# A change to a kernel

A Trainium2 kernel in raw Bass. Each change is traced through the code before it is run; then its result is given, and at the end why.

## The inputs

From the reference program:

~~~python
D_MODEL = 1024
BATCH = 1
SEQ = 1024
DEPTH = 1
DEC_BATCH = 8
DEC_SEQ = 4
PAST_LEN = 8192
PAGE_SIZE = 128
MIX_WIDTH = D_MODEL
POOL_WIDTH = MIX_WIDTH // 2
CONV_WIDTH = MIX_WIDTH - POOL_WIDTH
POOL_WINDOWS = (2, 4, 8, 16)
N_POOL_GROUPS = len(POOL_WINDOWS)
POOL_GROUP = POOL_WIDTH // N_POOL_GROUPS
POOL_STATE = max(POOL_WINDOWS) - 1
CONV_KERNEL = 31
CONV_STATE = CONV_KERNEL - 1
N_IN = POOL_WIDTH + 2 * CONV_WIDTH
PEER_HEADS = 8
PEER_KEY_DIM = 256
PEER_HALF = PEER_KEY_DIM // 2
N_KEYS = 128
N_EXPERTS = N_KEYS * N_KEYS
PEER_TOPK = 16
PEER_BLOCK = 128
N_MOD = 6
EPS = 1e-6
kernel_name = 'hybrid_pool_conformer_peer_adaln_step'
_drawn_inputs = setup_inputs
def setup_inputs(seed: int = 0) -> dict:
    key = jax.random.key(seed)
    ks = jax.random.split(key, 24)
    f32 = jnp.float32
    nrm = lambda k, shp, s: (jax.random.normal(k, shp, f32) * s).astype(f32)
    D = D_MODEL
    return {
        'x_prompt': nrm(ks[0], (BATCH, SEQ, D), 1.0),
        'x_sample': nrm(ks[1], (DEC_BATCH, DEC_SEQ, D), 1.0),
        'state_pool': nrm(ks[2], (DEPTH, DEC_BATCH, POOL_STATE, POOL_WIDTH), 1.0),
        'state_conv': nrm(ks[3], (DEPTH, DEC_BATCH, CONV_STATE, CONV_WIDTH), 0.5),
        'c_prompt': nrm(ks[4], (BATCH, D), 1.0),
        'c_sample': nrm(ks[5], (DEC_BATCH, D), 1.0),
        'w_ada': nrm(ks[6], (DEPTH, D, N_MOD * D), 0.5 * D ** -0.5),
        'b_ada': nrm(ks[7], (DEPTH, N_MOD * D), 0.02),
        'g_norm1': 1.0 + nrm(ks[8], (DEPTH, D), 0.05),
        'g_norm2': 1.0 + nrm(ks[9], (DEPTH, D), 0.05),
        'w_in': nrm(ks[10], (DEPTH, D, N_IN), D ** -0.5),
        'b_in': nrm(ks[11], (DEPTH, N_IN), 0.02),
        'w_pool': nrm(ks[12], (DEPTH, N_POOL_GROUPS, POOL_GROUP, POOL_GROUP), POOL_GROUP ** -0.5),
        'pool_scale': 1.0 + nrm(ks[13], (DEPTH, POOL_WIDTH), 0.1),
        'conv_w': nrm(ks[14], (DEPTH, CONV_KERNEL, 1, CONV_WIDTH), CONV_KERNEL ** -0.5),
        'conv_b': nrm(ks[15], (DEPTH, CONV_WIDTH), 0.02),
        'ln_g': 1.0 + nrm(ks[16], (DEPTH, CONV_WIDTH), 0.05),
        'ln_b': nrm(ks[17], (DEPTH, CONV_WIDTH), 0.02),
        'w_out': nrm(ks[18], (DEPTH, MIX_WIDTH, D), MIX_WIDTH ** -0.5),
        'b_out': nrm(ks[19], (DEPTH, D), 0.02),
        'w_query': nrm(ks[20], (DEPTH, D, PEER_HEADS * PEER_KEY_DIM), D ** -0.5),
        'sub_keys': nrm(ks[21], (DEPTH, PEER_HEADS, 2, N_KEYS, PEER_HALF), PEER_HALF ** -0.5),
        'u_table': nrm(ks[22], (DEPTH, N_EXPERTS, D), D ** -0.5),
        'v_table': nrm(ks[23], (DEPTH, N_EXPERTS, D), PEER_HEADS ** -0.5),
        'g_final': 1.0 + nrm(jax.random.fold_in(key, 99), (D,), 0.05),
    }
def setup_inputs(seed=0):
    import zlib
    import numpy as np
    out = dict(_drawn_inputs(seed))
    spreads = {}
    factors = {'g_norm2': 4.178,
     'b_in': 2.816,
     'pool_scale': 2.735,
     'conv_b': 8.0,
     'ln_g': 6.482,
     'ln_b': 21.447,
     'b_out': 6.887}
    for name, (base, spread) in spreads.items():
        noise = np.random.default_rng([zlib.crc32(name.encode()), seed]).standard_normal(out[name].shape)
        drawn = base * np.exp(spread * noise) if base else spread * noise
        out[name] = __import__('jax').numpy.asarray(drawn.astype(out[name].dtype))
    for name, factor in factors.items():
        out[name] = (out[name] * factor).astype(out[name].dtype)
    return out
~~~

## The kernel

This version passes the check below. Parts that the changes do not touch are left out, as marked.

~~~python
from contextlib import ExitStack
import concourse.bass as bass
from concourse import mybir
F32 = mybir.dt.float32
U32 = mybir.dt.uint32
ALU = mybir.AluOpType
ACT = mybir.ActivationFunctionType
AX = mybir.AxisListType.X
P = 128
D = 1024
KC = D // P
T = 1024
NB = T // P
NS = 8
TS = 4
S = NS * TS
# ... lines 17 to 20 left out
PS = 15
CK = 31
CS = CK - 1
GW = G * P
EPS = 1e-6
H = 8
K = 16
NKEY = 128
# ... lines 29 to 38 stand in the diff
LAST = NB - 1
SB = NB
GROUPS = [[0, 1], [2, 3, 4], [5, 6, 7, SB]]
# ... lines 42 to 48 stand in the diff
HK = KC // 2
def group_tiles(g):
    out = [("in", g, m, h) for m in range(3) for h in range(2)]
    out += [("out", g, n, i, h) for n in range(len(PASSES[g])) for i in range(2) for h in range(2)]
    return out + [("q", g, q, h) for q in range(PARTS) for h in range(2)]
# ... lines 54 to 64 left out
NTH = [sum(1 for j in range(i) if PLACE[j] == PLACE[i]) for i in range(len(TILES))]
# ... lines 66 to 68 left out
def rows(b):
    return P if b < NB else S
SCORES = [(0, 0), (1, 0), (2, 0), (0, 1), (1, 1), (2, 1), (3, 0), (3, 1)]
SCORES += [(part, b) for bs in GROUPS[1:] for part in range(PARTS) for b in bs]
SCORE_NO = {x: i for i, x in enumerate(SCORES)}
TOPS = [(part, b) for b in range(NB + 1) for part in range(PARTS)]
TOP_NO = {x: i for i, x in enumerate(TOPS)}
def query_steps(g):
    out = []
    for part in range(PARTS):
# ... lines 79 to 82 left out
        out.append(("s", part, bs[-1]))
# ... lines 84 to 86 left out
def top_steps(todo):
    out = []
    for i, x in enumerate(todo):
# ... lines 90 to 99 stand in the diff
    for i, b in enumerate(bs):
        out += [("xn", b)] + ([("gap", 2)] if i else []) + [("x", a) for a in bs[i - 1:i]]
    out += [("gap", 1), ("x", bs[-1])]
    out += [("gap", 2)] if SB in bs else []
# ... lines 104 to 106 left out
    out += [("mean", g), ("gap", 4 if g == 1 else 1), ("centre", g), ("gap", 1), ("square", g), ("gap", 1), ("var", g), ("gap", 1), ("silu", g), ("gap", 1)]
    for n, bl in enumerate(PASSES[g]):
        out += [("out", b, n, i, h) for i in range(2) for h in range(2) for b in bl]
        for b in bl:
            out += [("gap", 1 if b != SB else 3), ("add", b)]
        for b in bl:
            if b != SB:
                out += [("gap", 1), ("norm", b)]
        out += [("gap", 2)] + [("turn2", b) for b in bl if b != SB]
        if SB in bl:
            out += [("gap", 3), ("norm", SB), ("gap", 2), ("turn2", SB)]
# ... lines 118 to 120 left out
def lay_out():
    slots = [[] for _ in range((NB + 1) * NCH)]
    load = [0] * len(slots)
    scored = {}
    def cost(i):
        if i[0] in COST_BLOCK:
            return COST_BLOCK[i[0]] * sum(rows(b) for b in GROUPS[i[1]]) / P
        return COST.get(i[0], 0) / (2 if i[0] == "q" and i[2] == SB else 1)
    def fill(items, at, room):
        last = at
        for i in items:
            if i[0] == "gap":
                at = max(at, last + i[1])
# ... lines 134 to 140 stand in the diff
            last = at
            if i[0] == "s":
                scored["last"], scored[i[1:]] = at, at + 1
                for h in range(2):
                    slots[at + h].append(("best", *i[1:], h))
        return at
    def spread(items, s0, s1):
        n = sum(1 for i in items if i[0] == "top")
        at, last = float(s0), s0
        for i in items:
            if i[0] == "gap":
                at = max(at, last + i[1])
                continue
            if i[0] == "top" and i[3] == first_piece(i[2]) and i[1:3] in scored:
                at = max(at, scored[i[1:3]] + 1)
            last = int(at)
            slots[last].append(i)
            if i[0] == "top":
# ... lines 159 to 165 stand in the diff
            steps += [("state_out", s) for s in range(4)]
        at = fill(steps, at, ROOM[g])
    spread(top_steps([(part, 0) for part in range(1, PARTS)]), 0, 18)
    slots[5] += [("exp", 0, 0), ("nrm", 0, 0)]
    last = 0
    for b in range(1, NB + 1):
        last = spread(top_steps([(part, b) for part in range(PARTS)]), max(last, 24 + 30 * (b - 1)), min(24 + 30 * b, NB * NCH - 3))
    return slots
def build(nc, x_prompt, x_sample, state_pool, state_conv, c_prompt, c_sample, w_ada, b_ada, g_norm1, g_norm2,
# ... lines 175 to 178 left out
    mod_dram = nc.dram_tensor("mod_scratch", [12, P, P], F32, kind="Internal").ap()
    with ExitStack() as ctx:
        def sb(name, shape, dt=F32):
            return ctx.enter_context(nc.sbuf_tensor(name, shape, dt))
        def sem(name):
            return ctx.enter_context(nc.semaphore(name))
        ps = [ctx.enter_context(nc.psum_tensor(f"bank{i}", [P, HALF], F32)) for i in range(8)]
# ... lines 186 to 188 left out
        ident = sb("ident", [P, P])
# ... lines 190 to 216 left out
        BX = PS - 1
# ... lines 218 to 251 left out
        gate = sb("gate", [P, RING, H, K])
        eidf = sb("eidf", [P, 3, H * K])
        eid = sb("eid", [P, RING, H * K], U32)
        eids = sb("eids", [P, PK], U32)
        eidt = sb("eidt", [P, RING, P], U32)
        dot = sb("dot", [P, 2, H * K])
        act_w = sb("act_w", [P, H * K])
        actt = sb("actt", [P, P])
        XB, XW = 24, 280
        s_two = dring[:, :, :].rearrange("p (i a) k -> p i a k", i=2)
        act_x = sb("act_x", [P, 2, 4, XW])
# ... lines 263 to 300 left out
        c_in, par_in, wp_in, key_in, bada_in, g2_in, gfin_in = (
            sem(n) for n in ("c_in", "par_in", "wp_in", "key_in", "bada_in", "g2_in", "gfin_in"))
        w_at = [sem(f"w_at{i}") for i in range(len(places))]
        xr_in = [sem(f"xr_in{i}") for i in range(2)]
        bout0_in, gt1_in, mod2_in = (sem(n) for n in ("bout0_in", "gt1_in", "mod2_in"))
        bout_in, gt1s_in, mod2s_in, gt2_in, h2_in, y_in = (
            sem(n) for n in ("bout_in", "gt1s_in", "mod2s_in", "gt2_in", "h2_in", "y_in"))
        u_in = [sem(f"u_in{i}") for i in range(NU)]
        v_in = [sem(f"v_in{i}") for i in range(NV)]
        mod_stored = [sem(f"mod_stored{i}") for i in range(2)]
        mod_last = sem("mod_last")
        x1_stored = [sem(f"x1_stored{i}") for i in range(2)]
        h2_stored = [sem(f"h2_stored{i}") for i in range(2)]
        st_stored, y_stored = sem("st_stored"), sem("y_stored")
        const_ready, csil_ready, ct_ps, ct_ready, par_ps, par_ready, key_ps, key_ready, wp_ready = (
            sem(n) for n in ("const_ready", "csil_ready", "ct_ps", "ct_ready", "par_ps", "par_ready", "key_ps", "key_ready", "wp_ready"))
        mod_ps, mod_taken, modt_ps, modt_ready = (sem(n) for n in ("mod_ps", "mod_taken", "modt_ps", "modt_ready"))
        bada_zero, x_zero = sem("bada_zero"), sem("x_zero")
        xss, xstd, xn_ready, xt_ps, xt_taken, xs_ready = (
            sem(n) for n in ("xss", "xstd", "xn_ready", "xt_ps", "xt_taken", "xs_ready"))
        proj_ps, sig_ready, glu_done, hp_ready = (sem(n) for n in ("proj_ps", "sig_ready", "glu_done", "hp_ready"))
        diag_ready, diag_used, conv_taken, box_ready, pool_ps, pool_taken, head_ready = (
            sem(n) for n in ("diag_ready", "diag_used", "conv_taken", "box_ready", "pool_ps", "pool_taken", "head_ready"))
        mean_ps, xc_ready, sq_ready, var_ps, lnstd_ready, yn_ready, cm_ready = (
            sem(n) for n in ("mean_ps", "xc_ready", "sq_ready", "var_ps", "lnstd_ready", "yn_ready", "cm_ready"))
        zs_ps, zs_ready, new_ready, st_ps, st_ready = (sem(n) for n in ("zs_ps", "zs_ready", "new_ready", "st_ps", "st_ready"))
        mix_ps, x1_ready, ss_done, std_done, h2_ready, h2_ps, h2t_ready = (
# ... lines 328 to 340 stand in the diff
        def best(part, b):
            if b < 2:
                return sv[:, :, :], si[:, :, :]
            q = TOP_MEM[b]
            m = tops[:, part] if q == 4 else s_mem[:, q].rearrange("p a m -> p (a m)").rearrange("p (r v k) -> p r v k", r=PARTS, v=2)[:, part]
            return m[:, 0].rearrange("p (a k) -> p a k", a=4), m[:, 1].bitcast(U32).rearrange("p (a k) -> p a k", a=4)
        def norm_tile(b):
            return h2[:, b] if b < 2 else xr_at("x1", b)[0:rows(b)]
        def cols(b):
            i = GROUPS[GROUP_OF[b]].index(b)
            return i * P, rows(b)
        def h2_cols(b):
            return h2t[3] if b == SB else h2t[GROUPS[GROUP_OF[b]].index(b)]
        def pair(b):
            return PAIR[GROUPS[GROUP_OF[b]].index(b) % 2]
        def q_bank(b):
            return ps[2 + GROUPS[GROUP_OF[b]].index(b)]
# ... lines 358 to 373 left out
        XUSE = []
# ... lines 375 to 378 left out
        for s_, todo in enumerate(steps):
            for step in todo:
# ... lines 381 to 387 left out
                elif kind == "add":
                    transfers[s_ + 1].append(("x1", step[1]))
                    if step[1] == LAST:
                        transfers[s_ + 1].append(("gt1",))
                elif kind == "norm":
                    transfers[s_ + 2].append(("h2", step[1]))
                    if step[1] == LAST:
                        transfers[s_ + 2].append(("mod2",))
                elif kind == "turn2" and step[1] < LAST:
                    transfers[s_ + 1].append(("xr", XNO["x1", step[1]] + 2))
                elif kind == "state_out":
                    transfers[s_ + 1].append(("state", step[1]))
        transfers[12].append(("mod",))
# ... lines 401 to 406 left out
            h = t[-1] * HK * P
            return w[0, h:h + HK * P, n * HALF:(n + 1) * HALF].rearrange("(k p) n -> p k n", p=P)
# ... lines 409 to 415 stand in the diff
            k, m = (n - V_LAST) % (NV + NU), (n - V_LAST) // (NV + NU)
            if k < NV:
                return v_ring[:, k], v_in[k], V_LAST // NV + m
            return u_ring[:, k - NV], u_in[k - NV], U_ALL // NU + m
        def mod_row(eng, out, n, r, count, ready):
            src = mod_dram[2 * n:2 * n + 2].rearrange("n (j q) c -> q n j c", q=S)[r]
            eng.dma_start(out.rearrange("p (n j c) -> p n j c", n=2, j=4), src.unsqueeze(0).broadcast_to([count, 2, 4, P])).then_inc(ready, 16)
# ... lines 423 to 429 left out
        def _(sp):
# ... lines 431 to 434 left out
            def xr_load(i):
                use, b = XUSE[i]
                if i >= 2:
                    was, a = XUSE[i - 2]
# ... lines 439 to 454 left out
                else:
                    src = x_prompt[0, b * P:(b + 1) * P, :] if b < NB else x_sample.rearrange("b t d -> (b t) d")
                    sp.dma_start(xr[0:rows(b), i % 2], src).then_inc(xr_in[i % 2], 16)
# ... lines 458 to 460 left out
            def x1_store(b):
# ... lines 462 to 464 left out
                sp.dma_start(x1_dram[b * P:b * P + rows(b), :], xr_at("x1", b)[0:rows(b)]).then_inc(x1_stored[b % 2], 16)
            def h2_store(b):
# ... lines 467 to 469 left out
                sp.dma_start(h2_dram[b, 0:rows(b)], norm_tile(b)).then_inc(h2_stored[b % 2], 16)
# ... lines 471 to 476 left out
            def y_load(b):
                sp.wait_ge(x1_stored[b % 2], 16 * (b // 2 + 1))
                sp.dma_start(y[:, :], x1_dram[b * P:(b + 1) * P, :]).then_inc(y_in, 16)
            def y_store(b):
                sp.wait_ge(y_ready, b + 1)
                sp.dma_start(y_prompt[0, b * P:(b + 1) * P, :], y[:, :]).then_inc(y_stored, 16)
                sp.wait_ge(y_stored, (b + 1) * 16)
# ... lines 484 to 492 left out
            def state_store(s):
# ... lines 494 to 498 left out
                else:
                    for b in range(NS):
                        if s == 2:
                            sp.dma_start(pool_sample[0, b, PS - TS:PS, :], st_out[b * TS:(b + 1) * TS, 2]).then_inc(st_stored, 16)
                        else:
                            sp.dma_start(conv_sample[0, b, CS - TS:CS, :], st_out[b * TS:(b + 1) * TS, 3]).then_inc(st_stored, 16)
# ... lines 505 to 522 left out
            for row, n_rows, src in ((0, 12, b_in), (12, 4, conv_b), (16, 4, ln_g), (20, 4, ln_b), (24, 4, pool_scale), (28, 8, g_norm1)):
                sp.dma_start(prow[row:row + n_rows, :], src[0].rearrange("(c p) -> c p", p=P)).then_inc(par_in, 16)
# ... lines 525 to 547 left out
            sp.dma_start(pool_sample[0, :, 0:PS - TS, :], state_pool[0, :, TS:PS, :]).then_inc(st_stored, 16)
            sp.dma_start(conv_sample[0, :, 0:CS - TS, :], state_conv[0, :, TS:CS, :]).then_inc(st_stored, 16)
            for s, todo in enumerate(transfers):
                for t in todo:
# ... lines 552 to 564 left out
                        sample_mod2()
                    elif t[0] == "mod":
                        last_modulations()
# ... lines 568 to 576 stand in the diff
                sp.dma_start(y[j * S:j * S + NS, :], x1_dram[T:NT, :].rearrange("(r j) d -> j r d", j=TS)[j]).then_inc(y_in, 16)
                sp.dma_start(mod2[j * S:j * S + NS, GT2].rearrange("p (n j c) -> p n j c", n=2, j=4),
                             mod_dram[10:12].rearrange("n (j q) c -> q n j c", q=S)[1:NR]).then_inc(gt2_in, 16)
            sp.wait_ge(y_ready, NB + 1)
            for j in range(TS):
                sp.dma_start(y_sample[:, j, :], y[j * S:j * S + NS, :]).then_inc(y_stored, 16)
            sp.wait_ge(y_stored, NB * 16 + TS * 16)
            sp.wait_ge(st_stored, 16 * (4 + 2 * NS))
        @block.gpsimd
        def _(pool):
# ... lines 587 to 589 left out
            pool.memset(ident[:, :], 0.0)
            pool.drain()
            pool.affine_select(out=ident[:, :], in_=ident[:, :], compare_op=ALU.not_equal, fill=1.0, base=0,
# ... lines 593 to 637 left out
            def u_fetch(b, k):
                n = b * P + k
                if k % PK == 0:
                    if b < NB:
                        pool.wait_ge(found, TOP_NO[k // PK, b] + 1)
                    else:
                        pool.wait_ge(fold_ready, 1)
                if n >= NU:
                    pool.wait_ge(u_free, n - NU + 1)
                col = eid[:, b % RING, k:k + 1] if b < NB else eids[:, k:k + 1]
                pool.indirect_dma_start(u_ring[:, n % NU], None, u_table[0], bass.IndirectOffsetOnAxis(ap=col, axis=0)
# ... lines 649 to 658 stand in the diff
                    pool.wait_ge(v_free, n - NV - NU + 1)
# ... lines 660 to 666 stand in the diff
            for p in range(NB + 1):
                for c in range(NCH):
# ... lines 669 to 678 stand in the diff
            for i in range(S):
                v_fetch(NB, i)
        @block.scalar
        def _(act):
            act.wait_ge(c_in, 32)
            act.activation(csil, csil, ACT.Silu).then_inc(csil_ready, 1)
            def diagonals(g, c, q):
                if g == NG - 1 and c == 0 and q == 0:
                    act.wait_ge(s_used, PARTS * len(GROUPS[1]))
# ... lines 688 to 690 left out
                for j in range(4 * q, min(4 * q + 4, CK)):
                    last = act.activation(diag_at(g, c, j), ident[:, :], ACT.Copy, scale=cw[:, j, c:c + 1])
# ... lines 693 to 759 left out
            def query(part, b):
# ... lines 761 to 764 left out
                act.activation(qt[:, i % 2, :, 0:n], q_bank(b)[:, 0:4 * n].rearrange("p (a t) -> p a t", a=4), ACT.Copy).then_inc(qt_ready, 1)
            def take_scores(part, b):
                act.wait_ge(s_ps, SCORE_NO[part, b] + 1)
                if SCORE_NO[part, b] >= 2 * PARTS + 2:
                    act.wait_ge(s_used, SCORE_NO[part, b] - 2 * PARTS - 1)
                act.activation(s_at(part, b), ps[7][:, :].rearrange("p (a m) -> p a m", a=4), ACT.Copy).then_inc(s_taken, 1)
            def softmax(part, b):
                act.wait_ge(top_ready, TOP_NO[part, b] + 1)
                g = gate[:, b % RING, 2 * part:2 * part + 2, :]
                act.activation(g, g, ACT.Exp).then_inc(exp_ready, 1)
            def state_rows(s):
                act.wait_ge(st_ps, s + 1)
                n = (PS, CS, S, S)[s]
                act.activation(st_out[0:n, s], ps[2 + s % 2][0:n, :], ACT.Copy).then_inc(st_ready, 1)
            def gelu(b, part):
# ... lines 780 to 803 stand in the diff
            def next_tile(*used):
                i = tile_after(*used)
# ... lines 806 to 808 left out
            def keys(i):
                act.wait_ge(key_ps, i + 1)
                act.activation(keyt[:, 4 * i:4 * i + 4, :], ps[7 - i % 2][:, :].rearrange("p (a m) -> p a m", a=4), ACT.Copy).then_inc(key_ready, 1)
# ... lines 812 to 821 left out
            for m in (0, 2):
# ... lines 823 to 827 left out
                if m == 0:
# ... lines 829 to 835 left out
                    act.activation(wpn[:, :, :], wpn[:, :, :], ACT.Copy, scale=-1.0).then_inc(wp_ready, 1)
# ... lines 837 to 850 left out
            for part, b in SCORES[:2 * PARTS]:
                if (part, b) == (0, 1):
                    h2_root(1)
                    h2_columns(1)
                query(part, b)
# ... lines 856 to 867 stand in the diff
                        gelu(NB, 0)
                    for step in steps[p * NCH + c]:
# ... lines 870 to 909 left out
                            take_scores(*step[1:])
                        elif kind == "exp":
# ... lines 912 to 920 stand in the diff
            def modulation(n):
                dve.wait_ge(mod_ps, 2 * n + 2)
# ... lines 923 to 929 left out
                if n in (8, 9):
                    dve.drain()
                    last = dve.scalar_tensor_tensor(out=m, in0=m, scalar=1.0, in1=g2q[:, n - 8], op0=ALU.add, op1=ALU.mult)
                last.then_inc(mod_taken, 1)
            def norm_x(b):
                n = rows(b)
                x, s = xr_at("x", b)[0:n], sst[0:n, b % 2]
                xr_wait(dve, "x", b)
                dve.tensor_tensor_reduce(scratch[0:n, :], x, x, 1.0, 0.0, ALU.mult, ALU.add, s[:, 0:1]).then_inc(xss, 1)
# ... lines 939 to 941 left out
                dve.tensor_scalar(x, x, s[:, 2:3], None, ALU.mult).then_inc(xn_ready, 1)
# ... lines 943 to 949 left out
            def sample_columns():
                t0, n = cols(SB)
                dve.wait_ge(xt_taken, SB + 1)
# ... lines 953 to 977 left out
            def boxes(g):
                dve.wait_ge(hp_ready, g * G + G)
                todo = [(box_a, box_b, zp, BX + prompt_cols(g))]
# ... lines 981 to 1012 left out
            def scale(g):
# ... lines 1014 to 1018 left out
                dve.tensor_tensor(m, m, rs[:, 0:n].unsqueeze(1).broadcast_to([P, G, n]), ALU.mult).then_inc(yn_ready, 1)
            def add_x(b):
# ... lines 1021 to 1033 left out
                dve.tensor_tensor_reduce(scratch[0:n, :], x, x, 1.0, 0.0, ALU.mult, ALU.add, nst[0:n, b % 2, 0:1]).then_inc(ss_done, 1)
# ... lines 1035 to 1077 left out
            def key_numbers(a):
                shape = [P, 2, K, K]
                dve.tensor_tensor(hot[:, :, :, :], fhalff[:, :, a * K:(a + 1) * K].unsqueeze(3).broadcast_to(shape),
                                  iota[:, :].unsqueeze(1).unsqueeze(1).broadcast_to(shape), ALU.is_equal)
                dve.drain()
                dve.tensor_tensor(hot[:, :, :, :], hot[:, :, :, :], sif[:, a:4:2, :].unsqueeze(2).broadcast_to(shape), ALU.mult)
# ... lines 1084 to 1086 left out
            def piece(part, b, i):
                g = gate[:, b % RING, 2 * part:2 * part + 2, :]
                where = slice(part * PK, (part + 1) * PK)
# ... lines 1090 to 1092 left out
                elif i == 1:
                    key_top(part, b, 1)
                    key_top(part, b, 2)
# ... lines 1096 to 1101 stand in the diff
                    pair_top(part, b, 1)
                    dve.tensor_scalar(fhalf[:, :, 0:K], fpos[:, :, :], 4, None, ALU.logical_shift_right)
                    dve.tensor_scalar(fhalf[:, :, K:2 * K], fpos[:, :, :], K - 1, None, ALU.bitwise_and)
                    dve.drain()
                    dve.tensor_copy(fhalff[:, :, :], fhalf[:, :, :])
                elif i == 4:
                    dve.tensor_tensor(g, fv[:, :, :], fv[:, :, 0:1].broadcast_to([P, 2, K]), ALU.subtract)
                    dve.drain().then_inc(top_ready, 1)
                    key_numbers(0)
                else:
                    key_numbers(1)
                    e = eidf[:, b % 3, where]
                    dve.scalar_tensor_tensor(out=e.rearrange("p (a k) -> p a k", a=2),
                                             in0=keyno[:, 0], scalar=float(NKEY), in1=keyno[:, 1], op0=ALU.mult, op1=ALU.add)
                    dve.drain()
                    dve.tensor_copy(eid[:, b % RING, where], e)
                    dve.drain().then_inc(found, 1)
            def normalise(part, b):
                g = gate[:, b % RING, 2 * part:2 * part + 2, :]
                dve.wait_ge(exp_ready, TOP_NO[part, b] + 1)
                dve.tensor_reduce(fsum[:, 0:2], g, AX, ALU.add)
                dve.drain()
                dve.reciprocal(fsum[:, 0:2], fsum[:, 0:2])
# ... lines 1125 to 1134 stand in the diff
                    for c in range(G):
                        last = dve.tensor_copy(new_rows[:, a, c].rearrange("p (b t) -> p b t", b=NS), z[:, c, :, n:n + TS])
                last.then_inc(new_ready, 1)
            def chunk(b, c):
# ... lines 1139 to 1141 left out
                for j in range(CH):
                    k = c * CH + j
                    n = b * P + k
                    dve.wait_ge(u_in[n % NU], 16 * (n // NU + 1))
# ... lines 1146 to 1158 stand in the diff
                        part, where = slice(q * S, (q + 1) * S), slice(q * PK, (q + 1) * PK)
                        dve.tensor_tensor(act_w[part, where], dot[part, b % 2, 0:PK],
                                          gate[part, b % RING, 2 * q:2 * q + 2, :].rearrange("p h k -> p (h k)"), ALU.mult)
                dve.drain().then_inc(act_ready, 1)
            def finish(b):
                dve.wait_ge(v_free, P * (b + 1) if b < NB else P * NB + S)
                dve.wait_ge(gfin_in, 16)
                dve.wait_ge(gt2_in, 16 if b < NB else 16 * (1 + TS))
                for i in range(2):
                    dve.tensor_tensor(scratch[:, i * HALF:(i + 1) * HALF], acc[i][:, :], mod2[:, GT2, i * HALF:(i + 1) * HALF], ALU.mult)
                dve.drain().then_inc(acc_free, 1)
                dve.wait_ge(y_in, 16 * (b + 1 if b < NB else NB + TS))
                dve.tensor_tensor(y[:, :], y[:, :], scratch[:, :], ALU.add)
                dve.drain()
                dve.tensor_tensor_reduce(scratch[:, :], y[:, :], y[:, :], 1.0, 0.0, ALU.mult, ALU.add, st[:, 2:3]).then_inc(fin_ss, 1)
                dve.wait_ge(fin_std, b + 1)
                dve.reciprocal(st[:, 5:6], st[:, 3:4])
                dve.drain()
                dve.scalar_tensor_tensor(out=y[:, :], in0=y[:, :], scalar=st[:, 5:6], in1=gfin, op0=ALU.mult, op1=ALU.mult).then_inc(y_ready, 1)
                dve.drain()
# ... lines 1179 to 1194 left out
            dve.scalar_tensor_tensor(out=modt[:, 1], in0=m[:, KC:2 * KC, 0:NR], scalar=1.0, in1=g1t.unsqueeze(2).broadcast_to([P, KC, NR]),
                                     op0=ALU.add, op1=ALU.mult).then_inc(modt_ready, 1)
# ... lines 1197 to 1211 left out
            for p in range(NB + 1):
                for c in range(NCH):
# ... lines 1214 to 1216 left out
                    for step in steps[slot] if slot >= 0 else []:
# ... lines 1218 to 1241 left out
                        elif kind == "top":
                            piece(*step[1:])
# ... lines 1244 to 1265 stand in the diff
            def tile(*t):
                i = TILE_NO[t]
# ... lines 1268 to 1280 left out
            def modulation_turned(n):
                pe.wait_ge(mod_taken, n + 1)
                pe.transpose(ps[6][:, n * P:(n + 1) * P], modst[:, n % 2], ident[:, :]).then_inc(modt_ps, 1)
# ... lines 1284 to 1412 left out
            def scores(part, b):
# ... lines 1414 to 1419 left out
                for a in range(4):
                    if b < NB:
                        last = pe.matmul(ps[7][:, a * P:(a + 1) * P], qt[:, i % 2, a, :], keyt[:, part * 4 + a, :], start=True, stop=True)
                    else:
                        for j in range(4):
# ... lines 1425 to 1438 stand in the diff
                for c in range(G):
                    n = NS * PS
                    pe.transpose(ps[2][:, c * n:(c + 1) * n], sprow[:, c * P:(c + 1) * P], ident[0:n, 0:n])
                    for h in range(2):
                        last = pe.transpose(ps[3 + h][:, c * n:(c + 1) * n], scrow[:, h, c * P:(c + 1) * P], ident[0:n, 0:n])
                last.then_inc(zs_ps, 1)
            def states_out(s):
# ... lines 1446 to 1451 left out
                for c in range(G):
                    src = (zp[:, c, t:t + PS], zc[:, c, t:t + CS], new_rows[:, 0, c], new_rows[:, 1, c])[s]
# ... lines 1454 to 1466 stand in the diff
                i, r = c // 8, c % 8
                if r == 0:
                    pe.wait_ge(x_ready, 4 * b + i + 1)
# ... lines 1470 to 1476 stand in the diff
                        _, landed, times = v_place(n)
                        pe.wait_ge(landed, 16 * (times + 1))
                    for h in range(2):
                        for j in (j0, j0 + 1):
                            n = b * P + 4 * c + j
                            last = pe.matmul(acc[h][j * S:(j + 1) * S, :], act_x[:, i % 2, j, a:a + S],
                                             v_place(n)[0][:, h * HALF:(h + 1) * HALF], start=(c == 0), stop=(c == n_rows - 1))
                            if h:
                                last.then_inc(v_free, 1)
            pe.wait_ge(const_ready, 1)
            pe.wait_ge(csil_ready, 1)
            for k in range(KC):
                last = pe.transpose(ps[7][:, k * NR:(k + 1) * NR], csil[:, k * P:(k + 1) * P], ident[0:NR, 0:NR])
# ... lines 1490 to 1494 left out
            pe.transpose(ps[6][:, P:P + CK * G], cwrow, ident[0:CK * G, 0:CK * G]).then_inc(par_ps, 1)
# ... lines 1496 to 1526 left out
            for part, b in SCORES[:2 * PARTS]:
# ... lines 1528 to 1533 left out
                    for h in range(2):
                        mix(1, 0, 1, h)
            modulation(10)
# ... lines 1537 to 1546 stand in the diff
                            states_turned()
                        elif kind == "x":
                            x_turned(step[1])
# ... lines 1550 to 1562 left out
                            h2_turned(step[1])
                        elif kind == "q":
                            query(*step[1:])
# ... lines 1566 to 1575 stand in the diff
        'w_in', 'b_in', 'w_pool', 'pool_scale', 'conv_w', 'conv_b', 'ln_g', 'ln_b', 'w_out', 'b_out', 'w_query', 'sub_keys',
        'u_table', 'v_table', 'g_final']
_OUTS = [(1, T, D), (NS, TS, D), (1, 1, PS, GW), (1, 1, CS, GW), (1, NS, PS, GW), (1, NS, CS, GW)]
def kernel(**inputs):
# ... lines 1580 to 1585 left out
    for name in _INS:
        a = _np.ascontiguousarray(inputs[name])
        arrays[f"in_{name}_dram"] = a
        args.append(nc.dram_tensor(f"in_{name}_dram", a.shape, _mybir.dt.from_np(a.dtype), kind="ExternalInput").ap())
    for i, shape in enumerate(_OUTS):
        args.append(nc.dram_tensor(f"out_{i}_dram", shape, _mybir.dt.float32, kind="ExternalOutput").ap())
# ... lines 1592 to 1594 left out
~~~

## The check

Each version is built for the chip and then run in the instruction-level simulator with its race detector on. The run must end, and the outputs must be finite and agree with the reference within bounds. A version can fail by a data race, a semaphore race, a deadlock, NaN or inf, wrong values, a read of memory that it has not written, or a refusal by the build. The simulator fills memory that was never written with NaN and refuses most reads of bytes that still belong to an earlier tile.

## Change 1, to the kernel above

~~~diff
--- before.py
+++ after.py
@@ -29,10 +29,12 @@
 HALF = 512
 CH = 4
 NCH = P // CH
+LAG = NCH // 2
 NSG = S // 4
 PARTS = 4
 PK = H * K // PARTS
 PIECES = 6
+HK2 = H * K // 2
 NU = 6
 NV = 6
 RING = 3
@@ -42,7 +44,7 @@
 NG = len(GROUPS)
 GROUP_OF = {b: g for g, bs in enumerate(GROUPS) for b in bs}
 PASSES = [[bs[i:i + 2] for i in range(0, len(bs), 2)] for bs in GROUPS]
-ROOM = [None, 4.8, 4.6]
+ROOM = [None, 6.6, 6.4]
 MAXP = 3 * P
 MAXN = MAXP + S
 W_IN, W_OUT, W_Q = (2, 1, 0), (0, 1), (0, 1, 2, 3)
@@ -90,10 +92,10 @@
         was = todo[i - 1:i]
         out += [("top", *x, j) for j in range(first_piece(x[1]), 1)] + [("exp", *w) for w in was]
         out += [("top", *x, j) for j in range(max(1, first_piece(x[1])), 3)] + [("nrm", *w) for w in was]
-        last = [w[1] for w in was if w[0] == PARTS - 1]
-        out += [("turn", b) for b in last] + [("top", *x, i) for i in range(3, PIECES)] + [("turned", b) for b in last]
+        half = [(w[1], w[0] // 2) for w in was if w[0] % 2 and w != (1, SB)]
+        out += [("turn", *h) for h in half] + [("top", *x, 3), ("top", *x, 4)] + [("turned", *h) for h in half] + [("top", *x, 5)]
     b = todo[-1][1]
-    return out + [("gap", 1), ("exp", *todo[-1]), ("turn", b), ("gap", 1), ("nrm", *todo[-1]), ("gap", 1), ("turned", b)]
+    return out + [("gap", 1), ("exp", *todo[-1]), ("turn", b, 1), ("gap", 1), ("nrm", *todo[-1]), ("gap", 1), ("turned", b, 1)]
 def mixer_steps(g):
     bs = GROUPS[g]
     out = [("state",), ("gap", 1)] if SB in bs else []
@@ -134,7 +136,8 @@
                 continue
             if i[0] == "s":
                 at = max(at, scored.get("last", 0) + 2)
-            while load[at] >= (room if at >= NCH else 8):
+            while load[at] >= (room if at >= LAG else 8):
+                load[at + 1] += load[at] - (room if at >= LAG else 8)
                 at += 1
             slots[at].append(i)
             load[at] += cost(i)
@@ -159,7 +162,7 @@
                 at += max(s1 - at, 1) / n
                 n -= 1
         return last
-    at = 5
+    at = 2
     for g in range(1, NG):
         steps = mixer_steps(g) + [("gap", 1)] + query_steps(g)
         if SB in GROUPS[g]:
@@ -328,13 +331,18 @@
             sem(n) for n in ("mix_ps", "x1_ready", "ss_done", "std_done", "h2_ready", "h2_ps", "h2t_ready"))
         out_used, q_used, q_ps, qt_ready, s_ps, s_taken, s_used, top_ready, exp_ready, found = (
             sem(n) for n in ("out_used", "q_used", "q_ps", "qt_ready", "s_ps", "s_taken", "s_used", "top_ready", "exp_ready", "found"))
-        eidt_ps, eidt_ready, fold_ready = sem("eidt_ps"), sem("eidt_ready"), sem("fold_ready")
+        eidt_ps, eidt_ready, fold_ready, s0_used = sem("eidt_ps"), sem("eidt_ready"), sem("fold_ready"), sem("s0_used")
         u_free, v_free, gel_ready, act_ready, act_ps, act_taken, x_ready, acc_free, fin_ss, fin_std, y_ready = (
             sem(n) for n in ("u_free", "v_free", "gel_ready", "act_ready", "act_ps", "act_taken", "x_ready", "acc_free", "fin_ss", "fin_std", "y_ready"))
         steps = lay_out()
         DVE_LAG = 1
-        SPREAD_AT = (0, 1, 10, 18)
-        turned = [sum(1 for s_ in range((p + 1) * NCH) for step in steps[s_] if step[0] == "turn") for p in range(NB + 1)]
+        SPREAD_AT = (0, 1)
+        turned = [sum(1 for s_ in range(LAG * (i + 1)) for step in steps[s_] if step[0] == "turn") for i in range(2 * NB)]
+        turned.append(2 * NB + 1)
+        def halves(s):
+            return min(s // LAG, 2 * NB)
+        def v_chunk(s):
+            return divmod(s - LAG, NCH) if 0 <= s - LAG < NB * NCH else None
         def s_at(part, b):
             return s_two[:, SCORE_NO[part, b] % 2] if b > 1 else s_mem[:, part] if b else s0[:, part]
         TOP_MEM = {2: 4, 3: 0, 4: 1, 5: 2, 6: 3, 7: 4, SB: 0}
@@ -409,7 +417,7 @@
         def tile_after(*t):
             i = TILE_NO[t]
             return next((j for j in range(i + 1, len(TILES)) if PLACE[j] == PLACE[i]), None)
-        V_LAST, U_ALL = LAST * P + CH * (NSG + 2), NB * P + NSG * CH
+        V_LAST, U_ALL = LAST * P + CH * (LAG + NSG + 1), NB * P + NSG * CH
         def v_place(n):
             if n < V_LAST:
                 return v_ring[:, n % NV], v_in[n % NV], n // NV
@@ -568,9 +576,9 @@
                 p = s // NCH
                 if s % NCH == NCH - 2 and 0 < p < NB:
                     h2_load(p + 1)
-                if s % NCH == 3 and p >= 2:
-                    y_store(p - 2)
-                    y_load(p - 1)
+                if s % NCH == LAG + 3 and 0 < p < NB:
+                    y_store(p - 1)
+                    y_load(p)
             y_store(LAST)
             sp.wait_ge(x1_stored[SB % 2], 16 * (SB // 2 + 1))
             for j in range(TS):
@@ -649,10 +657,13 @@
                                         ).then_inc(u_in[n % NU], 16)
             def v_fetch(b, i):
                 n = b * P + i
-                if i == 0:
-                    pool.wait_ge(eidt_ready, b + 1)
+                h, pair_no = divmod(i, HK2)
+                if pair_no == 0:
+                    pool.wait_ge(eidt_ready, 2 * b + h + 1)
                 if n == 0:
                     pool.wait_ge(mod_ps, 2 * 12)
+                if n == 4:
+                    pool.wait_ge(s0_used, 1)
                 if V_LAST + NV <= n < V_LAST + NV + NU:
                     pool.wait_ge(u_free, n - V_LAST - NV + 1 + U_ALL - NU)
                 elif n >= V_LAST + NV + NU:
@@ -660,7 +671,7 @@
                 elif n >= NV:
                     pool.wait_ge(v_free, n - NV + 1)
                 place, landed, _ = v_place(n)
-                t = S * (i % 4) + i // 4 if b < NB else i
+                t = HK2 * h + 16 * (pair_no % 4) + pair_no // 4 if b < NB else i
                 pool.indirect_dma_start(place, None, v_table[0],
                                         bass.IndirectOffsetOnAxis(ap=eidt[:, b % RING, t:t + 1], axis=0)
                                         ).then_inc(landed, 16)
@@ -669,10 +680,11 @@
                     for j in range(CH):
                         if p < NB or c < NSG:
                             u_fetch(p, c * CH + j)
-                    for j in range(CH):
-                        if p:
-                            v_fetch(p - 1, c * CH + j)
-                    if p == 0 and c == NCH // 2:
+                    if v_chunk(p * NCH + c):
+                        b, vc = v_chunk(p * NCH + c)
+                        for j in range(CH):
+                            v_fetch(b, vc * CH + j)
+                    if p == 0 and c == LAG - 3:
                         pool.wait_ge(mod_taken, 12)
                         pool.memset(act_x[:, :, :, :], 0.0)
                         pool.drain().then_inc(x_zero, 1)
@@ -780,24 +792,27 @@
                 act.wait_ge(u_free, b * P + (part + 1) * PK)
                 g = dot[:, b % 2, part * PK:(part + 1) * PK]
                 act.activation(g, g, ACT.Gelu).then_inc(gel_ready, 1)
-            def take_weights(b):
-                act.wait_ge(act_ps, b + 1)
-                if b:
-                    act.wait_ge(x_ready, 4 * b)
+            def take_weights(b, h):
+                i = 2 * b + h
+                act.wait_ge(act_ps, i + 1)
+                if i:
+                    act.wait_ge(x_ready, 2 * i)
                 act.activation(actt[:, :], ps[6][:, P:2 * P], ACT.Copy).then_inc(act_taken, 1)
             def spread(b, i):
-                act.wait_ge(act_taken, b + 1)
+                act.wait_ge(act_taken, 2 * b + i // 2 + 1)
                 if b == 0 and i == 0:
                     act.wait_ge(x_zero, 1)
                 n = b * P + S * i
                 if n >= 2 * S:
                     act.wait_ge(v_free, n - S)
+                spots = act_x[:, i % 2, :, XB:XB + 8 * S].rearrange("p j (r c) -> p j r c", c=S)
                 if b < NB:
-                    src = actt[:, :].rearrange("p (j r) -> p j r", j=4)[:, :, 8 * i:8 * i + 8]
+                    src = actt[:, :].rearrange("p (j a q) -> p j a q", j=4, a=2)[:, :, :, 8 * (i % 2):8 * (i % 2) + 8]
+                    act.activation(spots[0:HK2, :, :, 0], src[0:HK2, :, 0], ACT.Copy)
+                    act.activation(spots[HK2:P, :, :, 16], src[HK2:P, :, 1], ACT.Copy).then_inc(x_ready, 1)
                 else:
-                    src = actt[:, 0:S].rearrange("p (r j) -> p j r", j=TS)
-                spots = act_x[:, i % 2, :, XB:XB + 8 * S].rearrange("p j (r c) -> p j r c", c=S)[:, :, :, 0]
-                act.activation(spots, src, ACT.Copy).then_inc(x_ready, 1)
+                    act.activation(spots[HK2:P, :, :, 16], spots[HK2:P, :, :, 17], ACT.Copy)
+                    act.activation(spots[:, :, :, 0], actt[:, 0:S].rearrange("p (r j) -> p j r", j=TS), ACT.Copy).then_inc(x_ready, 1)
             def fin_root(b):
                 act.wait_ge(fin_ss, b + 1)
                 act.activation(st[:, 3:4], st[:, 2:3], ACT.Sqrt, bias=eps_c[:, :], scale=1.0 / D).then_inc(fin_std, 1)
@@ -856,12 +871,18 @@
                 take_scores(part, b)
             for p in range(NB + 1):
                 for c in range(NCH):
-                    if p and c == 0:
-                        take_weights(p - 1)
-                    if p and c in SPREAD_AT:
-                        spread(p - 1, SPREAD_AT.index(c))
-                    if c == 0 and p > 1:
-                        fin_root(p - 2)
+                    if v_chunk(p * NCH + c):
+                        b, vc = v_chunk(p * NCH + c)
+                        h, i = divmod(vc, LAG)
+                        if i == 0:
+                            take_weights(b, h)
+                        if i in SPREAD_AT:
+                            spread(b, 2 * h + SPREAD_AT.index(i))
+                    if p == NB and c == NSG + 2:
+                        take_weights(NB, 0)
+                        spread(NB, 0)
+                    if c == LAG and p:
+                        fin_root(p - 1)
                     if p < NB and c % 8 == 7:
                         gelu(p, c // 8)
                     if p == NB and c == NSG - 1:
@@ -912,9 +933,6 @@
                             softmax(*step[1:])
                         elif kind == "state_out":
                             state_rows(step[1])
-            take_weights(NB)
-            spread(NB, 0)
-            fin_root(LAST)
             fin_root(NB)
         @block.vector
         def _(dve):
@@ -1096,6 +1114,8 @@
                 elif i == 2:
                     if b < 2:
                         key_top(part, b, 3)
+                    if (part, b) == (PARTS - 1, 0):
+                        dve.drain().then_inc(s0_used, 1)
                     dve.tensor_copy(sif[:, :, :], best(part, b)[1])
                     pair_top(part, b, 0)
                 elif i == 3:
@@ -1125,10 +1145,16 @@
                 dve.drain()
                 dve.tensor_tensor(g, g, fsum[:, 0:2].unsqueeze(2).broadcast_to([P, 2, K]), ALU.mult)
                 dve.drain()
-            def transposed_numbers(b):
-                dve.wait_ge(eidt_ps, b + 1)
-                n = rows(b)
-                dve.tensor_copy(eidt[:, b % RING, 0:n], ps[6][:, 0:n]).then_inc(eidt_ready, 1)
+            def transposed_numbers(b, h):
+                if b < NB:
+                    dve.wait_ge(eidt_ps, 2 * b + h + 1)
+                    to = eidt[:, b % RING, h * HK2:(h + 1) * HK2].rearrange("p (j q) -> p j q", j=4)
+                    src = ps[6][:, 0:P].rearrange("p (j a q) -> p j a q", j=4, a=2)
+                    dve.tensor_copy(to[0:HK2], src[0:HK2, :, 0])
+                    dve.tensor_copy(to[HK2:P], src[HK2:P, :, 1]).then_inc(eidt_ready, 1)
+                else:
+                    dve.wait_ge(eidt_ps, 2 * NB + 1)
+                    dve.tensor_copy(eidt[:, b % RING, 0:S], ps[6][:, 0:S]).then_inc(eidt_ready, 1)
             def new_states():
                 dve.wait_ge(q_ps, len(SCORES))
                 for a, (z, n) in enumerate(((zps, PS), (zcs, CS))):
@@ -1146,13 +1172,17 @@
                     dve.tensor_tensor_reduce(u_ring[:, n % NU], u_ring[:, n % NU], h2[:, b % 2], 1.0, 0.0, ALU.mult, ALU.add,
                                              dot[:, b % 2, k:k + 1]).then_inc(u_free, 1)
                 dve.drain()
-            def weigh(b):
+            def weigh(b, h):
                 if b < NB:
-                    dve.wait_ge(gel_ready, PARTS * (b + 1))
-                    dve.tensor_tensor(act_w[:, :], dot[:, b % 2], gate[:, b % RING].rearrange("p h k -> p (h k)"), ALU.mult)
+                    dve.wait_ge(gel_ready, PARTS * b + 2 * h + 2)
+                    if b:
+                        dve.wait_ge(act_ps, 2 * b + h - 1)
+                    where = slice(h * HK2, (h + 1) * HK2)
+                    dve.tensor_tensor(act_w[:, where], dot[:, b % 2, where],
+                                      gate[:, b % RING, h * H // 2:(h + 1) * H // 2].rearrange("p h k -> p (h k)"), ALU.mult)
                 else:
                     dve.wait_ge(gel_ready, PARTS * NB + 1)
-                    dve.wait_ge(act_ps, NB)
+                    dve.wait_ge(act_ps, 2 * NB)
                     dve.memset(act_w[:, :], 0.0)
                     dve.drain()
                     for q in range(4):
@@ -1244,22 +1274,23 @@
                         elif kind == "nrm":
                             normalise(*step[1:])
                         elif kind == "turned":
-                            transposed_numbers(step[1])
+                            transposed_numbers(*step[1:])
                         elif kind == "state_out" and step[1] == 0:
                             new_states()
                     if p == 0 and c in (8, 9):
                         modulation(2 + c)
                     if p and c == 0:
-                        weigh(p - 1)
-                    if p > 1 and c == 0:
-                        finish(p - 2)
+                        weigh(p - 1, 1)
+                    if p < NB and c == LAG:
+                        weigh(p, 0)
+                    if p and c == LAG:
+                        finish(p - 1)
                     if p == NB and c == NSG:
-                        weigh(NB)
+                        weigh(NB, 0)
                     if p == LAST and c == NCH - 1:
                         for q in range(4):
                             dve.tensor_copy(eids[q * S:(q + 1) * S, :], eid[q * S:(q + 1) * S, SB % RING, q * PK:(q + 1) * PK])
                         dve.drain().then_inc(fold_ready, 1)
-            finish(LAST)
             finish(NB)
         @block.tensor
         def _(pe):
@@ -1425,14 +1456,18 @@
                             last = pe.matmul(ps[7][j * S:(j + 1) * S, a * P:(a + 1) * P], qt[:, i % 2, a, 0:S], keyt[:, part * 4 + a, :],
                                              start=True, stop=True)
                 last.then_inc(s_ps, 1)
-            def numbers(b, p):
-                pe.wait_ge(found, TOP_NO[PARTS - 1, b] + 1)
-                if b:
-                    pe.wait_ge(eidt_ready, b)
-                if p:
-                    pe.wait_ge(act_taken, p)
-                n = rows(b)
-                pe.transpose(ps[6][:, 0:n], eidf[0:n, b % 3, :], ident[0:n, 0:n]).then_inc(eidt_ps, 1)
+            def numbers(b, h, s):
+                pe.wait_ge(found, TOP_NO[2 * h + 1, b] + 1)
+                if b + h:
+                    pe.wait_ge(eidt_ready, 2 * b + h if b < NB else 2 * b)
+                if halves(s):
+                    pe.wait_ge(act_taken, halves(s))
+                if b < NB:
+                    for a in range(2):
+                        last = pe.matmul(ps[6][a * HK2:(a + 1) * HK2, 0:P], eidf[:, b % 3, h * HK2:(h + 1) * HK2], ident[:, :], start=True, stop=True)
+                else:
+                    last = pe.transpose(ps[6][:, 0:S], eidf[0:S, b % 3, :], ident[0:S, 0:S])
+                last.then_inc(eidt_ps, 1)
             def states_turned():
                 xr_wait(pe, "state", 0)
                 xr_wait(pe, "state", 1)
@@ -1454,13 +1489,16 @@
                     n = (PS, CS, S, S)[s]
                     last = pe.transpose(ps[2 + s % 2][0:n, c * P:(c + 1) * P], src, ident[:, :])
                 last.then_inc(st_ps, 1)
-            def weights(b):
-                pe.wait_ge(act_ready, b + 1)
-                pe.wait_ge(eidt_ready, turned[min(b, LAST)])
-                if b:
-                    pe.wait_ge(act_taken, b)
+            def weights(b, h):
+                i = 2 * b + h
+                pe.wait_ge(act_ready, i + 1)
+                pe.wait_ge(eidt_ready, turned[i])
+                if i:
+                    pe.wait_ge(act_taken, i)
                 if b < NB:
-                    pe.transpose(ps[6][:, P:2 * P], act_w[:, :], ident[:, :]).then_inc(act_ps, 1)
+                    for a in range(2):
+                        last = pe.matmul(ps[6][a * HK2:(a + 1) * HK2, P:2 * P], act_w[:, h * HK2:(h + 1) * HK2], ident[:, :], start=True, stop=True)
+                    last.then_inc(act_ps, 1)
                 else:
                     pe.matmul(ps[6][:, P:P + S], act_w[:, :], sel[:, :], start=True, stop=True).then_inc(act_ps, 1)
             def tokens(b, c):
@@ -1470,7 +1508,7 @@
                 if c == 0 and b:
                     pe.wait_ge(acc_free, b)
                 n_rows = NCH if b < NB else NSG
-                a = XB + 31 * r - 8 * i
+                a = XB + 31 * r - 8 * (i % 2)
                 for j0 in (0, 2):
                     for j in (j0, j0 + 1):
                         n = b * P + 4 * c + j
@@ -1537,10 +1575,13 @@
             modulation(11)
             for p in range(NB + 1):
                 for c in range(NCH):
-                    if p:
-                        if c == 0:
-                            weights(p - 1)
-                        tokens(p - 1, c)
+                    if v_chunk(p * NCH + c):
+                        b, vc = v_chunk(p * NCH + c)
+                        if vc % LAG == 0:
+                            weights(b, vc // LAG)
+                        tokens(b, vc)
+                    if p == NB and c == NSG + 2:
+                        weights(NB, 0)
                     for step in steps[p * NCH + c]:
                         kind = step[0]
                         if kind == "state":
@@ -1566,10 +1607,9 @@
                         elif kind == "s":
                             scores(*step[1:])
                         elif kind == "turn":
-                            numbers(step[1], p)
+                            numbers(*step[1:], p * NCH + c)
                         elif kind == "state_out":
                             states_out(step[1])
-            weights(NB)
             for c in range(NSG):
                 tokens(NB, c)
 _INS = ['x_prompt', 'x_sample', 'state_pool', 'state_conv', 'c_prompt', 'c_sample', 'w_ada', 'b_ada', 'g_norm1', 'g_norm2',
~~~

### Trace

1. The diff, hunk by hunk.
- Constants: `LAG` = 16, `HK2` = 64, larger `ROOM`.
- `top_steps`: `turn`/`turned` per half block; `(1, SB)` skipped.
- `fill`: overflow carried to the next slot; start `at = 2`.
- New `s0_used`; `SPREAD_AT = (0, 1)`; `turned` per half; `halves`, `v_chunk`.
- `V_LAST` = 896 + 4·25 = 996.
- SP: `y_store(p - 1)`, `y_load(p)` at chunk 19.
- `v_fetch`: waits `eidt_ready` per half and `s0_used`; new column `t`; lagged 16 slots; `act_x` memset at c = 13.
- ScalarE: `take_weights(b, h)`, `spread` as two copies into `act_x`, moved calls, tail removed.
- VectorE: `s0_used` increment, `transposed_numbers`, `weigh` by halves, `finish(p - 1)` at c = 16.
- TensorE: `numbers`, `weights` as two 64-column matmuls into `ps[6]`; window `a`; lagged `tokens`.

2. Calls of `spread` in the ScalarE loop.
The lines are `h, i = divmod(vc, LAG)` and `if i in SPREAD_AT: spread(b, 2 * h + SPREAD_AT.index(i))`.
Block 0 runs in slots 16 to 47. Slot 16 (vc 0) gives `take_weights(0, 0)`, `spread(0, 0)`; slot 17 gives `spread(0, 1)`; slot 32 gives `take_weights(0, 1)`, `spread(0, 2)`; slot 33 gives `spread(0, 3)`.
`x_ready` rises 4 per block. That matches `pe.wait_ge(x_ready, 4 * b + i + 1)` with `i = c // 8`.

3. Can the `v_free` wait in `spread` be met where it now stands?
The wait is `n = b * P + S * i`, `if n >= 2 * S: act.wait_ge(v_free, n - S)`.
`tokens` raises `v_free` 4 per chunk. `spread(0, 3)` needs 96 − 32 = 64, that is chunks 0 to 15, issued on TensorE in slots 16 to 31. `spread(0, 2)` needs 32, `spread(1, 0)` needs 96 (chunks to 23, slot 39; called in slot 48), `spread(1, 1)` needs 128 (slot 47; called in slot 49). Each need lies in earlier slots, so no cycle forms here.

4. Half weights for block 0.
`weigh(0, 0)` at VectorE slot 16 waits `gel_ready` 2; `gelu(0, 1)` is at ScalarE slot 15 and needs `u_free` 64, chunks 0 to 15. The call of `chunk` is left out; at or before slot 16 it is met.
`weights(0, 0)` waits `act_ready` 1 and `eidt_ready` ≥ `turned[0]`, the turns in slots 0 to 15. With `spread(..., 0, 18)` over 18 tops, block 0's first `turn` lies near slot 9 and its `turned` near 11; the second `turn` is at slot 18, `turned` at 20. So `turned[0]` = 1, reached by slot 12.
`v_fetch(0, 64)` at Pool slot 32 waits `eidt_ready` 2, raised at about slot 21. Met.

5. Can a `turn` and its `turned` straddle a `weights` call and lock?
`weights` at slot 16(i+1) waits for every turn issued before it. The matching `turned` may sit a few slots later on VectorE. VectorE reaches it unless blocked behind TensorE.
At c = 16, `finish(p - 1)` waits `v_free` ≥ 128p, tokens up to slot 32p + 15, all before `weights(p, 0)`. `weigh(p, 0)` precedes it. `fin_std` comes from `fin_root(p - 1)`, which ScalarE issues after `take_weights(p, 0)`; that waits `act_ps`, so `weights(p, 0)`, so `turned[2p]`.
A turn before slot 32p + 16 whose `turned` falls after `finish` would deadlock. Block b runs from about 24 + 30(b−1), block 1 with 24 tops at 1.25 slots each. The first-half turn falls near +18.75 and `turned` near +21.25: block 1 at 42/45, block 2 at 72/75, block 3 at 102/105, block 7 at 222/225. Closing turns fall near 24 + 30b − 0.25 with `turned` two later: 54/56, 84/86, 114/116, 144/146, 174/176, 204/206.

6. Test those against the critical slots 48, 80, 112, 144, 176, 208, 240.
Block 5's closing pair: spread from `max(last, 144)`; `last` of block 4 is its `turned` slot. Block 1: start 24, step 1.25, last top at 24 + 23·1.25 = 52.75, then `at` = 54; `turn` 54, `nrm` 55, `turned` 56. Block 2 starts at max(56, 54) = 56 and still ends with `at` = 84. In general `turn` is at 24 + 30b and `turned` at 26 + 30b, since the final increment `max(s1 - at, 1) / 1` lands on s1.
Block 5: `turn` 174, `turned` 176. VectorE runs `slot` behind by `DVE_LAG = 1` (the line forming `slot` is left out; the name and the guard `slot >= 0` point to p·32 + c − 1). So `turned(5, 1)` runs in VectorE iteration 177.

7. Follow iteration 176 (p = 5, c = 16).
VectorE: steps of slot 175, `weigh(5, 0)`, then `finish(4)`, which reaches `dve.wait_ge(fin_std, b + 1)`.
ScalarE at 176: `take_weights(5, 0)` waits `act_ps` 11, and only afterwards comes `fin_root(4)`.
TensorE at 176: `weights(5, 0)`, i = 10, waits `eidt_ready` ≥ `turned[10]`, the turns in slots below 176, which include `turn(5, 1)` at 174: count 12.
The 12th increment is `transposed_numbers(5, 1)`, step of slot 176.

8. Resolve the count: block 5's second-half numbers at 174 are needed by `v_fetch(5, 64)` at slot 192, consistent. `turned[10]` = 2·6 = 12.
With a lag of 1, VectorE issues it in iteration 177, after `finish(4)`. The chain closes: `finish(4)` waits `fin_std` 5 → `fin_root(4)` behind `take_weights(5, 0)` → `act_ps` 11 → `weights(5, 0)` → `eidt_ready` 12 → behind `finish(4)`. With no lag the step would run first in iteration 176 and no cycle would form. A delay from `scored` moves the end only if the last top starts past 173; the values of `COST` are left out. Block 4 (turn 144, not below 144) is clear.

9. Remaining places, briefly.
- `numbers` and `weights` write partitions 0–63 and 64–127 of `ps[6]` with `start=True`; nothing accumulates. The Trainium skill's page on the partial sum buffer says only bits are cleared, not data.
- Data layout: column `t` = 64h + 16j + q holds tokens 32j + q and 32j + 16 + q; `spread` places them at offsets 0 and 16, matching `a`.
- `act_w` half reuse: `weigh` waits `act_ps` 2b + h − 1, the last read of that half.
- `act_x` memset and first `spread` are ordered by `x_zero`.
- The sample `spread` clears offset 16 from offset 17, then writes offset 0; disjoint columns.
- `s0_used` guards `v_ring` slot 4; the aliasing lines are left out.

10. Weighing. The data path and counts agree. The cycle at slot 176 holds on every schedule if the layout puts `turn(5, 1)` at 174 and VectorE lags one slot; both follow from printed constants, with the `slot` line and scoring delays unseen. An earlier race on aliased rings is possible but not shown. The forecast is a deadlock in `finish(4)`.

Verdict before the run: it deadlocks (chance of passing: 22 in 100).

### Result

The version deadlocked.

~~~text
DeadlockException: Deadlock detected!
simulate(): machine quiescent with 13 timeline(s) still parked — deadlock:
  Core 0: PE waits for DVE, DVE waits for PL, PL waits for PE.
  Core 0: PE is stuck at I-22737 (EventSemaphore, just before kernel.py:1500): eidt_ready (Sem212) is 14 and must be >= 15. DVE I-16022 (TensorCopy, kernel.py:1154) would add 1, but comes 10 instructions after I-16012, where DVE is stuck; 2 more instructions would add to it.
  Core 0: DVE is stuck at I-16012 (CustomDveAnt, kernel.py:1172): u_in4 (Sem133) is 2400 and must be >= 2416. PL I-7545 (DMACopy, kernel.py:656) would add 16, but comes 5 instructions after I-7536, where PL is stuck; 30 more instructions would add to it.
  Core 0: PL is stuck at 
~~~

## Trying a fix

The message parks TensorE in `weights` on `eidt_ready` 15, VectorE in `chunk` on `u_in4` 2416, Pool behind TensorE; the Pool text is cut. 2416 = 16·151 gives n = 904, block 7, k = 8: VectorE iteration 226. The call fitting `turned` = 15 is `weights(6, 1)` at slot 224, so the 15th turn, `(7, 0)`, lies before 224. Its `turned` copy follows that chunk, likely steps of slot 225. Tokens stopped at 832, so `v_fetch` n = 838 in Pool slot 225 waits for `v_free` 833, before slot 226's `u_fetch`. This is not the trace's `finish(4)` cycle. Turns per half and `weights` every 16 slots let a pair straddle a call. The wait keeps the two users of `ps[6]` apart, so it must stay. The layout should hold every straddling turn until after the call.

~~~diff
--- before.py
+++ after.py
@@ -174,4 +174,11 @@
     for b in range(1, NB + 1):
         last = spread(top_steps([(part, b) for part in range(PARTS)]), max(last, 24 + 30 * (b - 1)), min(24 + 30 * b, NB * NCH - 3))
+    turn_at = {step: s for s, todo in enumerate(slots) for step in todo if step[0] in ("turn", "turned")}
+    for step, s in turn_at.items():
+        if step[0] == "turn":
+            edge = turn_at[("turned", *step[1:])] // LAG * LAG
+            if edge > s:
+                slots[s].remove(step)
+                slots[edge].append(step)
     return slots
 def build(nc, x_prompt, x_sample, state_pool, state_conv, c_prompt, c_sample, w_ada, b_ada, g_norm1, g_norm2,
~~~

Turn `(7, 0)` moves to slot 224, behind `weights(6, 1)`, so `turned[13]` becomes 14, already reached. `numbers` then waits for `act_taken` 14, and `v_fetch(7, 0)` needs its numbers only at slot 240. Any other straddling pair, also one at a `finish` slot, would be moved alike. The risks are a left-out step in the target slot that needs the delayed copy, and a race or wrong value later than the point where this run stopped. Chance of passing: 77 in 100.

The patched version passed the check.

The run confirms that holding straddling turns until after `weights` ends this lock, and that nothing later fails the check; the patched version was not run on a chip. It cures the fault and keeps the change. It gives up the early issue of the moved `numbers`, bringing each nearer its copy. It rests on the computed layout: nothing stops a turn from moving onto the slot where `v_fetch` first needs that half. Whether other pairs moved is not shown.

## Why change 1 failed

`weights` waits for `eidt_ready >= turned[i]`, the count of `turn` steps placed before its slot. The wait can be met only if VectorE reaches the matching `turned` without TensorE's next tokens. Here VectorE first met `chunk`, whose row Pool would fetch only after a `v_fetch` that waited for those tokens. The place of `chunk` before the steps of a VectorE iteration is in left-out lines; the message bears it out, since the copy comes 10 instructions after the stuck one. The rule comes from the code: each engine runs its waits in program order.

The earlier kernel had this wait too, but one turn per block and one `weights` call every 32 slots, so its turns likely lay clear of those calls.

A chip would hang too; the Trainium skill, Debugging Trainium Hangs, names unsatisfiable semaphore waits as a cause.

The trace in hindsight. The forecast named the right kind of failure, by a wrong cycle. Step 5 asked the deciding question and wrote "block 7 at 222/225", which straddles 224, but followed only `finish`, not `chunk` and the rings behind it.

Step 6, "critical slots 48, 80, 112, 144, 176, 208, 240", is incomplete: `weights` runs every 16 slots.

The cycle that steps 7 and 8 close, and that step 10 forecasts as "a deadlock in `finish(4)`", is false for this run: TensorE got past `weights(5, 0)`. So step 6's "`turn` 174, `turned` 176" or its reading of the VectorE lag does not hold here, and step 10's "both follow from printed constants" is false. The slots 174/176 and "24 tops" rested on left-out `first_piece`, `COST` and `slot` lines. No race was reported before the stop, and the patched version showed none.

To carry over. When a schedule change adds steps counted by a wait such as `turned[i]`, test every slot where that wait is issued, and follow each wait the incrementing engine meets first, including ring fetches queued on Pool behind a `v_free` wait.
